# A change to a kernel

A Trainium2 kernel in Tile for eight cores. Each change is traced through the code before it is run; then its result is given, and at the end why.

## The inputs

From the reference program:

~~~python
D_MODEL = 1024
BATCH = 1
SEQ = 256
DEPTH = 2
D_CONV = D_MODEL
CONV_GROUPS = 8
SHORT_CONV_K = 3
D_RNN = D_MODEL
RNN_HEADS = 4
RNN_HEAD_DIM = D_RNN // RNN_HEADS
RNN_CONV_K = 4
LRU_C = 8.0
N_BRANCH = 2
D_FF = 2816
D_IN = 3 * D_CONV + 2 * D_RNN + N_BRANCH * D_MODEL
SPLITS = (D_CONV, 2 * D_CONV, 3 * D_CONV, 3 * D_CONV + D_RNN, 3 * D_CONV + 2 * D_RNN)
ALPHA = (2.0 * DEPTH) ** 0.25
BETA = (8.0 * DEPTH) ** -0.25
LN_EPS = 1e-5
kernel_name = "hybrid_shortconv_rglru_macaron_deepnorm"
_drawn_inputs = setup_float32
def setup_float32(seed: int = 0) -> dict:
    key = jax.random.key(0)
    ks = jax.random.split(key, 20)
    f32 = jnp.float32
    nrm = lambda k, shape, scale: jax.random.normal(k, shape, f32) * scale
    x = jax.random.normal(ks[0], (BATCH, SEQ, D_MODEL), f32)
    w_in = nrm(ks[1], (DEPTH, D_MODEL, D_IN), D_MODEL ** -0.5)
    b_merge = nrm(ks[2], (DEPTH, N_BRANCH * D_MODEL), 0.1)
    sc_w = nrm(ks[3], (DEPTH, SHORT_CONV_K, D_CONV), SHORT_CONV_K ** -0.5)
    rc_w = nrm(ks[4], (DEPTH, RNN_CONV_K, D_RNN), RNN_CONV_K ** -0.5)
    rc_b = nrm(ks[5], (DEPTH, D_RNN), 0.02)
    rg_w = nrm(ks[6], (DEPTH, 2, RNN_HEADS, RNN_HEAD_DIM, RNN_HEAD_DIM), RNN_HEAD_DIM ** -0.5)
    rg_b = nrm(ks[7], (DEPTH, 2, D_RNN), 0.1)
    u = jax.random.uniform(ks[8], (DEPTH, D_RNN), f32, 0.9, 0.999)
    s_a = u ** (1.0 / LRU_C)
    a_param = jnp.log(s_a) - jnp.log1p(-s_a)
    w_out_conv = nrm(ks[9], (DEPTH, D_CONV, D_MODEL), D_CONV ** -0.5)
    w_out_rnn = nrm(ks[10], (DEPTH, D_RNN, D_MODEL), D_RNN ** -0.5)
    w_o = nrm(ks[11], (DEPTH, D_MODEL, D_MODEL), BETA * D_MODEL ** -0.5)
    ffn_w1 = nrm(ks[12], (DEPTH, 2, D_MODEL, 2 * D_FF), D_MODEL ** -0.5)
    ffn_w2 = nrm(ks[13], (DEPTH, 2, D_FF, D_MODEL), BETA * D_FF ** -0.5)
    ln_g = 1.0 + nrm(ks[14], (DEPTH, 3, D_MODEL), 0.02)
    ln_b = nrm(ks[15], (DEPTH, 3, D_MODEL), 0.02)
    return {"x": x, "w_in": w_in, "b_merge": b_merge, "sc_w": sc_w, "rc_w": rc_w,
            "rc_b": rc_b, "rg_w": rg_w, "rg_b": rg_b, "a_param": a_param,
            "w_out_conv": w_out_conv, "w_out_rnn": w_out_rnn, "w_o": w_o,
            "ffn_w1": ffn_w1, "ffn_w2": ffn_w2, "ln_g": ln_g, "ln_b": ln_b}
def setup_float32(seed=0):
    import zlib
    import numpy as np
    out = dict(_drawn_inputs(seed))
    spreads = {}
    factors = {'b_merge': 5.035, 'rc_b': 3.927, 'rg_b': 8.0}
    for name, (base, spread) in spreads.items():
        noise = np.random.default_rng([zlib.crc32(name.encode()), seed]).standard_normal(out[name].shape)
        drawn = base * np.exp(spread * noise) if base else spread * noise
        out[name] = __import__('jax').numpy.asarray(drawn.astype(out[name].dtype))
    for name, factor in factors.items():
        out[name] = (out[name] * factor).astype(out[name].dtype)
    return out
def setup_inputs():
    return {k: jnp.asarray(v).astype(jnp.bfloat16) for k, v in setup_float32(0).items()}
~~~

## The kernel

This version passes the check below.

~~~python
import random
from concourse import mybir, bass
from concourse.masks import make_identity
BF = mybir.dt.bfloat16
F32 = mybir.dt.float32
I32 = mybir.dt.int32
ALU = mybir.AluOpType
AF = mybir.ActivationFunctionType
ALL = ("core_a", "core_b", "hbm")
PAIR = ("core_a", "core_b")
G8 = [list(range(8))]
D = 1024
DFF = 2816
FS = DFF // 8
ALPHA = 4.0 ** 0.25
EPS = 1e-5
ALPHA_HI = 1.4140625
MAGIC = float(0x5F3759DF)
C0, C1, C2 = 1.87661283, -1.25212918, 0.37551654
MM = 62
LV = 127
LEAD = 1700
TRIES = 0
class Null:
    def __getattr__(self, name):
        return self
    def __call__(self, *a, **k):
        return Null()
    def __getitem__(self, i):
        return self
    def __setitem__(self, i, v):
        pass
    def __enter__(self):
        return self
    def __exit__(self, *a):
        return False
    def __mul__(self, o):
        return self
    __add__ = __floordiv__ = __mod__ = __mul__
class Mark:
    def __init__(self, eng, fl):
        self.eng, self.fl = eng, fl
    def __getattr__(self, name):
        f = getattr(self.eng, name)
        def call(*a, **k):
            i = f(*a, **k)
            if self.fl.on:
                self.fl.marks.append((self.fl.end, i))
            return i
        return call
class Flow:
    def __init__(self, bias):
        self.bias = bias
        self.seen = []
        self.free = {}
        self.procs = []
        self.ev = {}
        self.n = 0
        self.cur = None
        self.fill = None
        self.on = False
        self.start = 0.0
        self.end = 0.0
        self.marks = []
        self.resv = {}
    def spawn(self, gen, vt=0.0, prio=0, h=None):
        self.n += 1
        c = self.cur
        name = (*c[7], c[8]) if c else (self.n,)
        if c:
            c[8] += 100
        p = [vt, prio, self.n, gen, None, h if h is not None else (c[5] if c else 0), 0.0, name, 0]
        self.procs.append(p)
        self._advance(p)
        self.cur = c
    def _advance(self, p):
        self.cur = p
        try:
            p[4] = next(p[3])
            p[8] += 1
            op = (p[7], p[8])
            self.seen.append(op)
            p[6] = self.bias.get(op, 0.0)
        except StopIteration:
            self.procs.remove(p)
    def fire(self, name, delay=0.0):
        self.ev[name] = self.cur[0] + delay
    def run(self):
        while self.procs:
            best = None
            for p in self.procs:
                r = p[4]
                if r[0] == "wait":
                    if r[1] not in self.ev:
                        continue
                    start = max(p[0], self.ev[r[1]])
                else:
                    start = max(p[0], self.free.get(r[0], 0.0))
                    if r[0] == "DMA" and len(r) > 3:
                        for t in sorted(self.resv.values()):
                            if start + r[1] > t - r[3] and start < t + 700:
                                start = t + 730
                key = (start + p[6], p[1], p[5], p[0], p[2])
                if best is None or key < best[0]:
                    best = (key, start, p)
            assert best is not None, [p[4] for p in self.procs]
            _, start, p = best
            r = p[4]
            if r[0] == "wait":
                p[0] = start
            else:
                eng, dur = r[0], r[1]
                self.start = start
                late = 0
                if eng == "PE" and self.fill:
                    late = self.fill(self.free.get("PE", 0.0), start, dur)
                    dur += late
                self.free[eng] = self.end = start + dur
                p[0] = start + (r[2] + late if len(r) > 2 else dur + 200)
            self._advance(p)
def input_shard_spec():
    return {
        "sc_w": (None, None, ALL),
        "rc_w": (None, None, PAIR),
        "rc_b": (None, PAIR),
        "rg_w": (None, None, PAIR, None, "hbm"),
        "rg_b": (None, None, ALL),
        "a_param": (None, ALL),
        "w_out_conv": (None, None, ALL),
        "w_out_rnn": (None, None, ALL),
        "w_o": (None, ALL, None),
        "ffn_w2": (None, None, ALL, None),
    }
def kernel(tc, ins, outs):
    body(tc, ins, outs[0], Flow(order()), True)
def timed(bias):
    fl = Flow(bias)
    try:
        body(Null(), Null(), Null(), fl, False)
    except AssertionError:
        return 1e9, fl.seen
    return max(fl.free.values()), fl.seen
def order():
    rng = random.Random(1)
    best = {}
    t, seen = timed(best)
    for _ in range(TRIES):
        bias = dict(best)
        for _ in range(rng.choice((1, 1, 2, 4))):
            op = rng.choice(seen)
            if op in bias and rng.random() < 0.5:
                del bias[op]
            else:
                bias[op] = rng.uniform(-350.0, 700.0)
        u, now = timed(bias)
        if u <= t:
            t, best, seen = u, bias, now
    return best
def body(tc, ins, out, fl, real):
    nc = tc.nc
    ds = bass.ds if real else Null()
    pid = nc.sync.partition_id()
    vpid = nc.vector.partition_id()
    gpid = nc.gpsimd.partition_id()
    V, S, P, T = Mark(nc.vector, fl), Mark(nc.scalar, fl), nc.gpsimd, Mark(nc.tensor, fl)
    Sync = mybir.DependencyInfo(mybir.DependencyClass.Sync, mybir.DependencyReason.DATA)
    E = mybir.EngineType
    with tc.sbuf_pool(name="w", bufs=1) as wp, tc.sbuf_pool(name="act", bufs=2) as ap, tc.psum_pool(
        name="ps", bufs=7
    ) as pp, tc.psum_pool(name="warm", bufs=1) as warmp, tc.manual_schedule(engines={E.PE, E.Activation, E.DVE, E.Pool, E.SP}):
        def bank(shape, dt=F32):
            return pp.tile(shape, dt, name="ps", tag="ps")
        wz = wp.tile([128, 512], BF, name="wz")
        V.memset(wz[:], 0.0)
        wps = warmp.tile([128, 512], F32, name="wps")
        cols = []
        def cold(t):
            n = 0
            for at, c in reversed(cols):
                if at <= t - 5100:
                    break
                if at < t - 1700:
                    n += c
            return n < 2900
        def recent(t):
            n = 0
            for at, c in reversed(cols):
                if at <= t - 3400:
                    break
                n += c
            return n
        def keep_warm(free, start, dur):
            t = free
            while t + (430 if cold(t) else 260) < start - 350:
                if recent(t) < 4200:
                    nc.tensor.matmul(wps[:], wz[:, 0:128], wz[:], start=True, stop=True)
                    cols.append((t, 512))
                t += 430 if cold(t) else 260
            cols.append((start + dur / 2, dur / MM * 128))
            return dur * 0.65 if cold(start) else 0
        mm = T.matmul
        def bias(dst, i):
            mm(dst, brow[:, i, :], one[:], start=True, stop=False)
        W1 = {(l, s): wp.tile([128, 2, 8, FS], BF, name=f"w1_{l}{s}") for l in (0, 1) for s in (0, 1)}
        xtok = [W1[1, 1][:, h].rearrange("p k c -> p (k c)")[:, 0:D] for h in (0, 1)]
        xin = ins["x"][0].rearrange("(h p) f -> p h f", p=128)
        nc.sync.dma_start(out=xtok[0], in_=xin[:, 0])
        apar = wp.tile([2, 128], BF, name="apar")
        nc.scalar.dma_start(out=apar[:], in_=ins["a_param"][:, :])
        nc.scalar.dma_start(out=xtok[1], in_=xin[:, 1])
        ident = wp.tile([128, 128], BF, name="ident")
        if real:
            make_identity(nc, ident[:])
        ones = wp.tile([128, 128], BF, name="ones")
        V.memset(ones[:], 1.0 / D)
        al = wp.tile([128, 2, 128], BF, name="al")
        ahi = ALPHA_HI
        V.tensor_scalar(al[:, 0], ident[:], ahi, None, ALU.mult)
        V.tensor_scalar(al[:, 1], ident[:], ALPHA - ahi, None, ALU.mult)
        prm1 = wp.tile([96, 128], BF, name="prm1")
        prm2 = wp.tile([36, 128], BF, name="prm2")
        P.memset(prm2[:], 0.0)
        nc.gpsimd.dma_start(out=prm1[0:48], in_=ins["ln_g"].rearrange("l i (t p) -> (l i t) p", p=128))
        nc.gpsimd.dma_start(out=prm1[48:96], in_=ins["ln_b"].rearrange("l i (t p) -> (l i t) p", p=128))
        nc.gpsimd.dma_start(out=prm2[0:16], in_=ins["rc_w"].rearrange("l i (t p) -> (l i t) p", p=128))
        nc.gpsimd.dma_start(out=prm2[20:26], in_=ins["sc_w"].rearrange("l i p -> (l i) p"))
        brow = wp.tile([128, 4, 128], BF, name="brow")
        P.memset(brow[:], 0.0)
        nc.gpsimd.dma_start(out=brow[0:1], in_=ins["rc_b"].rearrange("l (t p) -> (l t) p", p=128).unsqueeze(0))
        nc.gpsimd.dma_start(out=prm2[28:32], in_=ins["rg_b"].rearrange("l g p -> (l g) p"))
        nc.gpsimd.dma_start(
            out=prm2[32:36],
            in_=ins["b_merge"].rearrange("l (g c) -> (l g) c", g=2)[:, ds(gpid * 128, 128)],
        )
        one = wp.tile([128, 128], BF, name="one")
        V.memset(one[:], 1.0)
        W2, WIN, RG, WOC, WOR, WO = {}, {}, {}, {}, {}, {}
        for l in (0, 1):
            for s in (0, 1):
                W2[l, s] = wp.tile([128, 3, D], BF, name=f"w2_{l}{s}")
                V.memset(W2[l, s][0:32, 2, :], 0.0)
        def load(dur, name, dst, src):
            yield "DMA", dur, dur, 1 if fl.start < 30000 else 500
            i = nc.sync.dma_start(out=dst, in_=src)
            best = None
            for m in reversed(fl.marks):
                if fl.start > 9000 and m[0] <= fl.start - LEAD and (best is None or m[0] > best[0]):
                    best = m
            if best is not None:
                tc.add_manual_dep(i.ins, best[1].ins.name, Sync, reason="pace")
            if name is not None:
                fl.fire(name, 1000)
        def load_ffn(l, s):
            src = ins["ffn_w1"][l, s].rearrange("(k p) c -> p k c", p=128)
            n = 4 if (l, s) == (0, 0) else 2
            for gu in (0, 1):
                for k in range(0, 8, n):
                    yield from load(
                        275 * n,
                        ("w1", l, s, gu, k // 4 * 4) if (k + n) % 4 == 0 else None,
                        W1[l, s][:, gu, k : k + n, :],
                        src[:, k : k + n, ds(pid * FS + gu * DFF, FS)],
                    )
            src2 = ins["ffn_w2"][l, s]
            for k in (0, 1):
                yield from load(790, None, W2[l, s][:, k, :], src2[k * 128 : k * 128 + 128])
            yield from load(600, ("w2", l, s), W2[l, s][32:128, 2, :], src2[256:352])
        def load_mix(l):
            src = ins["w_in"][l].rearrange("(k p) c -> p k c", p=128)
            seg = {}
            WIN[l] = seg
            xr = wp.tile([128, 8, 256], BF, name=f"wxr{l}")
            seg["xe"], seg["xo"] = xr[:, :, 0:128], xr[:, :, 128:256]
            for k in (0, 4):
                yield from load(
                    800,
                    ("xe", l) if k else None,
                    xr[:, k : k + 4, :],
                    src[:, k : k + 4, ds((pid // 2) * 256 + 3 * D, 256)],
                )
            fl.fire(("xo", l), 1000)
            RG[l] = wp.tile([128, 2, 2, 128], BF, name=f"rg{l}")
            for g in (0, 1):
                yield from load(
                    370, ("rg", l) if g else None, RG[l][:, g], ins["rg_w"][l, g, 0].rearrange("(k p) c -> p k c", p=128)
                )
            for n, o in (("c", D), ("v", 2 * D), ("b", 0), ("y", 4 * D), ("ga", 5 * D), ("gb", 6 * D)):
                t = wp.tile([128, 8, 128], BF, name=f"w{n}{l}")
                seg[n] = t[:]
                for k in (0, 4):
                    yield from load(
                        730,
                        (n, l) if k else None,
                        t[:, k : k + 4, :],
                        src[:, k : k + 4, ds(pid * 128 + o, 128)],
                    )
            WOC[l] = wp.tile([128, 8, 128], BF, name=f"woc{l}")
            src = ins["w_out_conv"][l].rearrange("(k p) c -> p k c", p=128)
            for k in (0, 4):
                yield from load(730, ("woc", l) if k else None, WOC[l][:, k : k + 4], src[:, k : k + 4])
            WOR[l] = wp.tile([128, 8, 128], BF, name=f"wor{l}")
            src = ins["w_out_rnn"][l].rearrange("(k p) c -> p k c", p=128)
            for k in (0, 4):
                yield from load(730, ("wor", l) if k else None, WOR[l][:, k : k + 4], src[:, k : k + 4])
            WO[l] = wp.tile([128, D], BF, name=f"wo{l}")
            yield from load(760, ("wo", l), WO[l][:], ins["w_o"][l])
        def loader():
            yield from load_ffn(0, 0)
            yield from load_mix(0)
            yield from load_ffn(0, 1)
            yield from load_ffn(1, 0)
            yield from load_mix(1)
            yield from load_ffn(1, 1)
        A2A, AGX, UA, UB = {}, {}, {}, {}
        for h in (0, 1):
            UA[h] = wp.tile([128, 8, 128], BF, name=f"ua{h}")
            UB[h] = wp.tile([128, 8, 128], BF, name=f"ub{h}")
            for s in (0, 1, 2):
                for g in (0, 1):
                    A2A[s, h, g] = wp.tile([128, 8, 64], BF, name=f"a2a{s}{h}{g}")
                    AGX[s, h, g] = wp.tile([128, 8, 64], BF, name=f"agx{s}{h}{g}")
        shared = [t[:] for d in (A2A, AGX, UA, UB) for t in d.values()]
        sp = wp.tile([128, 2], F32, name="sp")
        tw = wp.tile([128, 1], F32, name="tw")
        cp4 = wp.tile([128, 2], F32, name="cp4")
        X, XHL = {}, {}
        GEN = {0: 0, 1: 0}
        lnp = wp.tile([128, 2, 2, 3, 8], F32, name="lnp")
        chp = wp.tile([128, 36], F32, name="chp")
        hb = wp.tile([128, 8], F32, name="hb")
        DSC = {l: wp.tile([128, 3, 128], BF, name=f"dsc{l}") for l in (0, 1)}
        DRC = {l: wp.tile([128, 2, 4, 128], BF, name=f"drc{l}") for l in (0, 1)}
        CV = {l: wp.tile([128, 2 + 256], BF, name=f"cv{l}") for l in (0, 1)}
        XB = {l: wp.tile([128, 2, 3 + 256], BF, name=f"xb{l}") for l in (0, 1)}
        for l in (0, 1):
            V.memset(CV[l][:, 0:2], 0.0)
            V.memset(XB[l][:, :, 0:3], 0.0)
        def start(h):
            yield "PE", 500, 800
            pt = bank([128, 8, 128], BF)
            for f in range(8):
                T.transpose(pt[:, f, :], xtok[h][:, f * 128 : (f + 1) * 128], ident[:])
            if h:
                pap = bank([128, 2], BF)
                T.transpose(pap[:], apar[:], ident[0:2, 0:2])
                S.activation(sp[:], pap[:], AF.Softplus, scale=-1.0)
                S.activation(tw[:], sp[:, 0:1], AF.Tanh)
                P.tensor_scalar(cp4[:], sp[:], 4.0, None, ALU.mult)
            X[h] = []
            for g in (0, 1):
                yield "V", 330, 330
                xg = ap.tile([128, 8, 64], BF, name=f"x0_{h}{g}", tag="as", bufs=6)
                V.tensor_copy(
                    xg[:].rearrange("p r (f j) -> p f r j", j=16),
                    pt[:, g * 4 : g * 4 + 4, :].rearrange("p f (r j) -> p f r j", j=16),
                )
                X[h].append(xg)
                fl.fire(("x", h, 0, g), 200)
            fl.spawn(start_res(h), fl.cur[0])
            yield from half(h)
        def start_res(h):
            yield "V", 200
            xa = ap.tile([128, 128], BF, name="xb", tag="xb", bufs=4)
            for g in (0, 1):
                V.tensor_copy(
                    xa[:, g * 64 : g * 64 + 64], X[h][g][:, ds(vpid, 1), :].rearrange("p a f -> p (a f)")
                )
            XHL[h] = (xa[:], None)
        def params():
            yield "PE", 250, 500
            pt = bank([128, 128], BF)
            T.transpose(pt[:, 0:36], prm2[:], ident[0:36, 0:36])
            pt1 = bank([128, 128], BF)
            T.transpose(pt1[:, 0:96], prm1[:], ident[0:96, 0:96])
            yield "V", 350
            V.tensor_copy(chp[:], pt[:, 0:36])
            V.tensor_scalar(hb[:], chp[:, 28:36], 0.5, None, ALU.mult)
            V.tensor_copy(lnp[:].rearrange("p a l i t -> p (a l i t)"), pt1[:, 0:96])
            fl.spawn(diags(), fl.cur[0])
        def diags():
            for l in (0, 1):
                if l:
                    yield "wait", ("ua", 0, 0)
                for t in (0, 1):
                    yield "POOL", 1300
                    w = chp[:, l * 8 + t : l * 8 + t + 7 : 2].unsqueeze(2).to_broadcast([128, 4, 128])
                    P.tensor_tensor(DRC[l][:, t], ident[:].unsqueeze(1).to_broadcast([128, 4, 128]), w, ALU.mult)
                if l == 0:
                    fl.fire("par")
                yield "POOL", 1000
                w = chp[:, 20 + l * 3 : 23 + l * 3].unsqueeze(2).to_broadcast([128, 3, 128])
                P.tensor_tensor(DSC[l][:], ident[:].unsqueeze(1).to_broadcast([128, 3, 128]), w, ALU.mult)
        cm = tc.collective(replica_groups=G8, shared_outs=shared, sems=56)
        cc = cm.__enter__()
        sem_i = [0]
        def xchg(dst, src, made, dur, **kw):
            yield "POOL", 100, 450
            fl.resv[id(dst)] = fl.cur[0]
            s = cc.sems[sem_i[0]]
            sem_i[0] += 1
            cc.remote_dma_broadcast_einops(dst[:], src, remote_sem=s, **kw)
            cc.wait_inc(s, 16, acquire=[dst[:]])
            yield "DMA", dur, dur + 400
            fl.resv.pop(id(dst))
        def a2a(dst, src, made):
            return xchg(dst, src, made, 365, rearrange="R p S f -> S p R f")
        def gather(dst, src, made, dur=365):
            return xchg(dst, src, made, dur, repeat="R p f -> S p R f")
        def expect(dst, delay):
            fl.resv[id(dst)] = fl.cur[0] + delay
        def rsqrt(v, y, t, p, dur):
            yield "V", dur, dur + LV
            V.tensor_scalar(y.bitcast(I32), v.bitcast(I32), -0.5, MAGIC, ALU.mult, ALU.add)
            yield "V", dur, dur + LV
            V.tensor_tensor(t, y, y, ALU.mult)
            yield "V", dur, dur + LV
            V.tensor_tensor(t, t, v, ALU.mult)
            yield "V", dur, dur + LV
            V.tensor_scalar(p, t, C2, C1, ALU.mult, ALU.add)
            yield "V", dur, dur + LV
            V.tensor_tensor(t, p, t, ALU.mult)
        def evac(dst, src, scale, eng):
            if eng == "ACT":
                return S.activation(dst, src, AF.Copy, scale=scale)
            return V.tensor_scalar(dst, src, scale, None, ALU.mult)
        def send(s, h, g, po, scale, done):
            expect(A2A[s, h, g], 1100)
            src = ap.tile([128, 8, 4, 16], BF, name="as", tag="as", bufs=6)
            e, dur = ("ACT", 480) if g else ("V", 600)
            yield e, dur
            made = evac(
                src[:].rearrange("p r f j -> p f r j"), po[:].rearrange("p f (r j) -> p f r j", j=16), scale, e
            )
            yield from a2a(A2A[s, h, g], src[:].rearrange("p r f j -> p r (f j)"), made)
            fl.fire(done)
        def spread(s, h, g, src, made, done):
            yield from gather(AGX[s, h, g], src, made)
            fl.fire(done)
        def reduce_ln(l, s, h):
            xh, xl = XHL[h]
            zz = ap.tile([128, 2, 128], BF, name="zz")
            z = ap.tile([128, 8, 16], F32, name="z")
            key = ("zz", l, s, h)
            def part(g):
                c = slice(g * 64, g * 64 + 64)
                sm = bank([128, 64])
                yield "PE", MM, MM
                first = (al[:, 0], xh), (al[:, 1], xh)
                if xl is not None:
                    first = (ident[:], xh), (ident[:], xl)
                for i in (0, 1):
                    mm(sm[:], first[i][0], first[i][1][:, c], start=(i == 0), stop=False)
                yield "wait", ("a2a", l, s, h, g)
                yield "PE", 8 * MM / 2, 8 * MM / 2 + 200
                for r in range(8):
                    mm(sm[:], ident[:], A2A[s, h, g][:, r, :], start=False, stop=(r == 7))
                yield "ACT", 105, 105
                S.activation(zz[:, 1, c], sm[:], AF.Square)
                yield "ACT", 105, 105
                S.copy(zz[:, 0, c], sm[:])
                fl.fire((*key, g), 200)
                yield "ACT", 105, 0
                S.copy(z[:].rearrange("p f j -> p (f j)")[:, c], sm[:])
            fl.spawn(part(0), fl.cur[0])
            fl.spawn(part(1), fl.cur[0])
            st = bank([128, 2, 16])
            for g in (0, 1):
                yield "wait", (*key, g)
                yield "PE", 4 * 25, 300 if g else 100
                for f in range(4 * g, 4 * g + 4):
                    mm(st[:], ones[:], zz[:, :, f * 16 : f * 16 + 16], start=(f == 0), stop=(f == 7))
            expect(AGX[s, h, 0], 2700)
            mu2 = ap.tile([128, 16], F32, name="mu2")
            yield "ACT", 64, 210
            S.activation(mu2[:], st[:, 0], AF.Square)
            v = ap.tile([128, 16], F32, name="v")
            yield "V", 85, 0
            V.scalar_tensor_tensor(v[:], st[:, 1], EPS, mu2[:], ALU.add, ALU.subtract)
            mu = ap.tile([128, 16], F32, name="mu")
            yield "V", 80, 210
            V.tensor_copy(mu[:], st[:, 0])
            g = lnp[:, 0, l, s, :].unsqueeze(2).to_broadcast([128, 8, 16])
            b = lnp[:, 1, l, s, :].unsqueeze(2).to_broadcast([128, 8, 16])
            zc = ap.tile([128, 8, 16], F32, name="zc")
            zg = ap.tile([128, 8, 16], F32, name="zg")
            yield "POOL", 870, 0
            P.tensor_tensor(zc[:], z[:], mu[:].unsqueeze(1).to_broadcast([128, 8, 16]), ALU.subtract)
            P.tensor_tensor(zg[:], zc[:], g, ALU.mult)
            zg_at = fl.free["POOL"] + 200
            y = ap.tile([128, 16], F32, name="y")
            t = ap.tile([128, 16], F32, name="t")
            pq = ap.tile([128, 16], F32, name="pq")
            yield from rsqrt(v[:], y[:], t[:], pq[:], 85)
            yield "V", 85, 85 + LV
            V.scalar_tensor_tensor(y[:], t[:], C0, y[:], ALU.add, ALU.mult)
            fl.cur[0] = max(fl.cur[0], zg_at)
            zn = ap.tile([128, 8, 16], F32, name="zn")
            xb = ap.tile([128, 8, 16], BF, name="xb", bufs=4)
            GEN[h] += 1
            for g in (0, 1):
                f = slice(g * 4, g * 4 + 4)
                yield "V", 135, 135
                V.tensor_tensor(zn[:, f], zg[:, f], y[:].unsqueeze(1).to_broadcast([128, 4, 16]), ALU.mult)
            for g in (0, 1):
                f = slice(g * 4, g * 4 + 4)
                yield "V", 135, 135
                made = V.tensor_tensor(xb[:, f], zn[:, f], b[:, f], ALU.add)
                fl.spawn(
                    spread(s, h, g, xb[:, f].rearrange("p f j -> p (f j)"), made, ("x", h, GEN[h], g)), fl.cur[0] + 200
                )
            fl.spawn(next_res(h, zn, b), fl.cur[0] + 200, 2)
            X[h] = [AGX[s, h, 0], AGX[s, h, 1]]
        def next_res(h, zn, b):
            xr = ap.tile([128, 8, 16], F32, name="xr")
            rh = ap.tile([128, 8, 16], BF, name="rh")
            rl = ap.tile([128, 8, 16], BF, name="rl")
            yield "POOL", 400, 400
            P.tensor_tensor(xr[:], zn[:], b, ALU.add)
            yield "POOL", 300, 300
            P.tensor_scalar(xr[:], xr[:], ALPHA, None, ALU.mult)
            yield "POOL", 300, 300
            P.tensor_copy(rh[:], xr[:])
            yield "POOL", 400, 400
            P.tensor_tensor(rl[:], xr[:], rh[:], ALU.subtract)
            XHL[h] = (rh[:].rearrange("p f j -> p (f j)"), rl[:].rearrange("p f j -> p (f j)"))
        def xk(x, k):
            return x[k // 4][:, :, k % 4 * 16 : k % 4 * 16 + 16]
        def mm8(dst, w, x, first=True):
            for k in range(8):
                i = mm(dst, w(k), xk(x, k), start=(first and k == 0), stop=(k == 7))
        def up(l, s, h, gu, ps, x):
            w1 = W1[l, s]
            fl.cur[1] = 1
            for kc in (0, 4):
                yield "wait", ("w1", l, s, gu, kc)
                yield "wait", ("x", h, GEN[h], kc // 4)
                for m, o in enumerate((0, 128, 224)):
                    yield "PE", 4 * MM, 4 * MM
                    for k in range(kc, kc + 4):
                        mm(
                            ps[:, m, :],
                            w1[:, gu, k, o : o + 128],
                            xk(x, k),
                            start=(k == 0 and m == 0),
                            stop=(k == 7 and m == 2),
                        )
            fl.cur[1] = 0
        def ffn(l, s, h, ls):
            x = X[h]
            w2 = W2[l, s]
            key = ("ffn", l, s, h)
            pg = bank([128, 3, 128])
            yield from up(l, s, h, 0, pg, x)
            sg = ap.tile([128, 3, 128], F32, name="sg")
            hh = ap.tile([128, 3, 128], BF, name="hh")
            def silu():
                th = sg
                yield "ACT", 371
                S.activation(th[:], pg[:], AF.Tanh, scale=0.5)
                yield "V", 469
                V.scalar_tensor_tensor(sg[:], th[:], 1.0, pg[:], ALU.add, ALU.mult)
                fl.fire(key + ("sg",))
            fl.spawn(silu(), fl.cur[0] + 250)
            pu = bank([128, 3, 128])
            yield from up(l, s, h, 1, pu, x)
            fl.spawn(gate_all(key, hh, sg, pu), fl.cur[0] + 250)
            po = [bank([128, 4, 128]), bank([128, 4, 128])]
            yield "wait", ("w2", l, s)
            expect(A2A[ls, h, 0], 2300)
            for g in (0, 1):
                for k in range(3):
                    yield "wait", key + (k,)
                    yield "PE", 4 * MM, 4 * MM
                    for f in range(4):
                        c = (g * 4 + f) * 128
                        mm(
                            po[g][:, f, :],
                            w2[:, k, c : c + 128],
                            hh[:, k, :],
                            start=(k == 0 and f == 0),
                            stop=(k == 2 and f == 3),
                        )
                fl.spawn(send(ls, h, g, po[g], 0.25, ("a2a", l, ls, h, g)), fl.cur[0] + 200)
            yield from reduce_ln(l, ls, h)
        def gate_all(key, hh, sg, pu):
            yield "wait", key + ("sg",)
            for m in range(3):
                yield "V", 200
                V.tensor_tensor(hh[:, m], sg[:, m], pu[:, m, :], ALU.mult)
                fl.fire(key + (m,))
        HLAST = {}
        def rnn(l, h):
            x = X[h]
            xb = XB[l]
            t0 = h * 128
            px = bank([128, 2, 128])
            fl.cur[1] = 1
            yield "wait", ("xe", l)
            for kc in (0, 4):
                yield "wait", ("x", h, GEN[h], kc // 4)
                for i, n in enumerate(("xe", "xo")):
                    yield "PE", 4 * MM, 4 * MM
                    for k in range(kc, kc + 4):
                        mm(
                            px[:, i, :],
                            WIN[l][n][:, k, :],
                            xk(x, k),
                            start=(i == 0 and k == 0),
                            stop=(i == 1 and k == 7),
                        )
            fl.cur[0] += 250
            fl.fire(("inproj", l, h))
            fl.cur[1] = 0
            yield "ACT", 260
            S.copy(xb[:, :, 3 + t0 : 131 + t0], px[:])
            if h == 0:
                fl.fire(("xb", l))
            else:
                yield "wait", ("xb", l)
            yield "wait", "par"
            pc = bank([128, 2, 128])
            yield "PE", 10 * MM, 10 * MM + 250
            for t in (0, 1):
                bias(pc[:, t, :], l * 2 + t)
                for i in range(4):
                    k = mm(pc[:, t, :], DRC[l][:, t, i, :], xb[:, t, t0 + i : t0 + i + 128], start=False, stop=(i == 3))
            xc = ap.tile([128, 2, 128], BF, name="xc")
            yield "ACT", 264
            S.copy(xc[:], pc[:])
            yield "wait", ("rg", l)
            pg = bank([128, 2, 128])
            yield "PE", 4 * MM, 4 * MM + 200
            for g in (1, 0):
                for k in (0, 1):
                    mm(pg[:, 1 - g, :], RG[l][:, g, k, :], xc[:, k, :], start=(k == 0), stop=(k == 1))
            th = ap.tile([128, 2, 128], F32, name="thg")
            for i in (0, 1):
                yield "ACT", 251, 0
                if i == 0:
                    thr_at = fl.cur[0] + 251 + 150
                c = l * 2 + 1 - i
                S.activation(th[:, i], pg[:, i, :], AF.Tanh, scale=0.5, bias=hb[:, c : c + 1])
            fl.cur[0] = thr_at
            thi = th[:, 1]
            arg = ap.tile([128, 128], F32, name="arg")
            yield "V", 256, 256 + 150
            V.tensor_scalar(arg[:], th[:, 0], cp4[:, l : l + 1], cp4[:, l : l + 1], ALU.mult, ALU.add)
            tl = ap.tile([128, 128], F32, name="tl")
            yield "ACT", 200, 200
            S.activation(tl[:], arg[:], AF.Tanh)
            e2 = ap.tile([128, 128], F32, name="e2")
            yield "ACT", 200, 200
            S.activation(e2[:], arg[:], AF.Exp, scale=-2.0)
            a = ap.tile([128, 128], F32, name="a")
            yield "ACT", 200, 0
            S.activation(a[:], arg[:], AF.Exp, scale=-1.0)
            fl.cur[0] += 200
            gi = ap.tile([128, 128], F32, name="gi")
            yield "V", 135, 0
            V.tensor_scalar(gi[:], thi, 0.5, 0.5, ALU.mult, ALU.add)
            m2 = ap.tile([128, 128], F32, name="m2")
            yield "V", 200, 200 + LV
            V.scalar_tensor_tensor(m2[:], e2[:], 1.0, tl[:], ALU.add, ALU.mult)
            if h == 0:
                V.memset(m2[:, 0:1], 1.0)
            vq = ap.tile([128, 128], F32, name="vq")
            y = ap.tile([128, 128], F32, name="ym")
            own = xc[:, ds(gpid % 2, 1), :].rearrange("p a f -> p (a f)")
            def gated():
                yield "POOL", 420, 420
                P.tensor_tensor(vq[:], m2[:], own, ALU.mult)
                yield "POOL", 420, 420
                P.tensor_tensor(vq[:], vq[:], gi[:], ALU.mult)
                yield "wait", ("y0", l, h)
                yield "POOL", 420, 600
                P.tensor_tensor(vq[:], vq[:], y[:], ALU.mult)
                fl.fire(("q", l, h))
            t = ap.tile([128, 128], F32, name="tm")
            pq = ap.tile([128, 128], F32, name="pm")
            fl.spawn(gated(), fl.cur[0] + 80)
            r = rsqrt(m2[:], y[:], t[:], pq[:], 200)
            yield next(r)
            yield next(r)
            fl.fire(("y0", l, h), 80)
            yield from r
            bb = ap.tile([128, 128], F32, name="bb")
            yield "wait", ("q", l, h)
            yield "V", 200, 200 + LV
            V.scalar_tensor_tensor(bb[:], t[:], C0, vq[:], ALU.add, ALU.mult)
            hs = ap.tile([128, 128], F32, name="hs")
            if h:
                yield "wait", ("hs", l)
            yield "V", 320
            V.tensor_tensor_scan(hs[:], a[:], bb[:], 0.0 if h == 0 else HLAST[l][:, 127:128], ALU.mult, ALU.add)
            HLAST[l] = hs
            if h == 0:
                fl.fire(("hs", l))
            ub = ap.tile([128, 128], BF, name="ubs")
            yield "wait", ("gl", l, h)
            yield "V", 200
            made = V.scalar_tensor_tensor(ub[:], hs[:], 0.5, GL[h][:], ALU.mult, ALU.mult)
            yield from gather(UB[h], ub[:], made, 730)
            fl.fire(("ub", l, h))
        GL, TG = {}, {}
        def conv(l, h):
            x = X[h]
            cv = CV[l]
            t0 = h * 128
            yield "wait", ("inproj", l, h)
            fl.cur[0] -= 250
            pcv = bank([128, 4, 128])
            for i, n in enumerate(("c", "v", "b", "y")):
                yield "wait", (n, l)
                yield "PE", 8 * MM, 8 * MM
                mm8(pcv[:, i, :], lambda k: WIN[l][n][:, k, :], x)
            fl.spawn(conv2(l, h, pcv), fl.cur[0] + 250, 0)
            pga = bank([128, 2, 128])
            tgab = ap.tile([128, 2, 128], F32, name="tgab")
            for i, n in enumerate(("ga", "gb")):
                yield "wait", (n, l)
                yield "PE", 8 * MM, 8 * MM
                mm8(pga[:, i, :], lambda k: WIN[l][n][:, k, :], x)
            fl.cur[0] += 200
            for i in (0, 1):
                yield "ACT", 251, 251
                c = 4 + l * 2 + i
                S.activation(tgab[:, i], pga[:, i, :], AF.Tanh, scale=0.5, bias=hb[:, c : c + 1])
            TG[h] = tgab
            fl.fire(("tg", l, h))
        def conv2(l, h, pcv):
            cv = CV[l]
            t0 = h * 128
            csb = ap.tile([128, 2, 128], F32, name="csb")
            yield "ACT", 160
            S.copy(csb[:, 0], pcv[:, 0, :])
            yield "V", 200
            V.tensor_tensor(cv[:, 2 + t0 : 130 + t0], csb[:, 0], pcv[:, 1, :], ALU.mult)
            if h == 0:
                fl.fire(("cv", l))
            else:
                yield "wait", ("cv", l)
            yield "ACT", 160, 0
            S.copy(csb[:, 1], pcv[:, 2, :])
            pc = bank([128, 128])
            expect(UA[h], 1100)
            yield "PE", 3 * MM, 3 * MM + 250
            for i in range(3):
                k = mm(pc[:], DSC[l][:, i, :], cv[:, t0 + i : t0 + i + 128], start=(i == 0), stop=(i == 2))
            ua = ap.tile([128, 128], BF, name="uas")
            yield "V", 200
            made = V.tensor_tensor(ua[:], csb[:, 1], pc[:], ALU.mult)
            fl.spawn(send_ua(l, h, ua, made), fl.cur[0], 0)
            yb = pcv[:, 3, :]
            y2 = ap.tile([128, 128], F32, name="y2")
            yield "ACT", 200
            S.activation(y2[:], yb, AF.Square)
            yield "V", 200
            V.scalar_tensor_tensor(y2[:], y2[:], 1.0 / 0.044715, yb, ALU.add, ALU.mult)
            tg = ap.tile([128, 128], F32, name="tg")
            yield "ACT", 200
            S.activation(tg[:], y2[:], AF.Tanh, scale=0.7978845608028654 * 0.044715)
            gl = ap.tile([128, 128], F32, name="gl")
            yield "V", 200
            V.scalar_tensor_tensor(gl[:], tg[:], 1.0, yb, ALU.add, ALU.mult)
            GL[h] = gl
            fl.fire(("gl", l, h))
        def send_ua(l, h, ua, made):
            yield from gather(UA[h], ua[:], made, 730)
            fl.fire(("ua", l, h))
        def mixer(l, h):
            fl.spawn(conv(l, h), fl.cur[0], 2)
            me = fl.cur
            yield from rnn(l, h)
            py = bank([128, 2, 128])
            mmt = ap.tile([128, 2, 128], F32, name="mm")
            for i, (w, u, n, wn) in enumerate(((WOC[l], UA[h], "ua", "woc"), (WOR[l], UB[h], "ub", "wor"))):
                yield "wait", (n, l, h)
                yield "wait", (wn, l)
                yield "PE", 8 * MM, 8 * MM
                for r in range(8):
                    k = mm(py[:, i, :], w[:, r, :], u[:, r, :], start=(r == 0), stop=(r == 7))
            yield "wait", ("tg", l, h)
            fl.cur[0] += 250
            yield "V", 330
            V.scalar_tensor_tensor(mmt[:], TG[h][:], 1.0, py[:], ALU.add, ALU.mult)
            m = ap.tile([128, 128], BF, name="m")
            expect(A2A[1, h, 0], 1700)
            yield "V", 200
            V.tensor_tensor(m[:], mmt[:, 0], mmt[:, 1], ALU.add)
            yield "wait", ("wo", l)
            po = [bank([128, 4, 128]), bank([128, 4, 128])]
            for g in (0, 1):
                yield "PE", 4 * MM, 4 * MM
                for f in range(4):
                    c = (g * 4 + f) * 128
                    mm(po[g][:, f, :], WO[l][:, c : c + 128], m[:], start=True, stop=True)
                fl.spawn(send(1, h, g, po[g], 0.5, ("a2a", l, 1, h, g)), fl.cur[0] + 200)
            yield from reduce_ln(l, 1, h)
        def half(h):
            for l in (0, 1):
                yield from ffn(l, 0, h, 0)
                yield from mixer(l, h)
                yield from ffn(l, 1, h, 2)
            for k, e in ((0, "ACT"), (1, "V")):
                yield "wait", ("x", h, GEN[h], k)
                pt = bank([128, 4, 128], BF)
                xf = ap.tile([128, 4, 128], BF, name=f"xf{k}", tag="sg", bufs=2)
                yield "V", 200
                V.tensor_copy(
                    xf[:].rearrange("p f (r j) -> p f r j", j=16), X[h][k][:].rearrange("p r (f j) -> p f r j", j=16)
                )
                yield "PE", 4 * MM, 4 * MM
                for f in range(4):
                    T.transpose(pt[:, f, :], xf[:, f, :], ident[:])
                yield e, 480, 0
                ot = ap.tile([128, 512], BF, name="ot", tag="as", bufs=6)
                (S.copy if e == "ACT" else V.tensor_copy)(ot[:], pt[:].rearrange("p f t -> p (f t)"))
                (nc.sync if h == 0 or k else nc.scalar).dma_start(
                    out=out[0, h * 128 : h * 128 + 128, k * 512 : k * 512 + 512], in_=ot[:]
                )
        fl.fill = keep_warm
        fl.free["PE"] = 800.0
        fl.on = True
        fl.spawn(loader(), 3000.0, prio=1)
        fl.spawn(params(), 11200.0)
        for h in (0, 1):
            fl.spawn(start(h), 3050.0 + 900 * h, h=h)
        fl.run()
        cm.__exit__(None, None, None)
~~~

## The check

Each version is built for the chip and then run in the instruction-level simulator with its race detector on. The run must end, and the outputs must be finite and agree with the reference within bounds. A version can fail by a data race, a semaphore race, a deadlock, NaN or inf, wrong values, a read of memory that it has not written, or a refusal by the build. The simulator fills memory that was never written with NaN and refuses most reads of bytes that still belong to an earlier tile. Tile gives a tile its slot at its first write; tiles of one tag take their slots in the order in which the code first writes them, while other ready work may be reordered; a deadlock over slots is found when the kernel is built. The race detector takes semaphore waits and drains, with what follows from them, as order. Queue order serves between TensorE's matmuls and transposes, except in the row-tile case below; on another engine it does not order a compute instruction's write after an earlier compute instruction's read, whatever the distance. It also counts as data races, when nothing orders them, two engines on one PSUM bank and 32-partition quadrant, reads included; two matmuls from different row tiles of one tiling mode into one bank and quadrant; and two Pool instructions in which different Q7 cores both read or both write the same 16 partitions, the cores being counted from each operand's start partition. A wait on an engine's compute instruction covers its earlier compute instructions. Most reads of SBUF or PSUM bytes last written under another tensor's name are refused, padding included.

## Change 1, to the kernel above

~~~diff
--- before.py
+++ after.py
@@ -20,7 +20,7 @@
 MM = 62
 LV = 127
 LEAD = 1700
-TRIES = 0
+TRIES = 3000
 class Null:
     def __getattr__(self, name):
         return self
@@ -366,6 +366,7 @@
                     xa[:, g * 64 : g * 64 + 64], X[h][g][:, ds(vpid, 1), :].rearrange("p a f -> p (a f)")
                 )
             XHL[h] = (xa[:], None)
+            fl.fire(("res", h, 0))
         def params():
             yield "PE", 250, 500
             pt = bank([128, 128], BF)
@@ -437,12 +438,14 @@
             yield from gather(AGX[s, h, g], src, made)
             fl.fire(done)
         def reduce_ln(l, s, h):
-            xh, xl = XHL[h]
+            res = ("res", h, GEN[h])
             zz = ap.tile([128, 2, 128], BF, name="zz")
             z = ap.tile([128, 8, 16], F32, name="z")
             key = ("zz", l, s, h)
             def part(g):
                 c = slice(g * 64, g * 64 + 64)
+                yield "wait", res
+                xh, xl = XHL[h]
                 sm = bank([128, 64])
                 yield "PE", MM, MM
                 first = (al[:, 0], xh), (al[:, 1], xh)
@@ -508,9 +511,9 @@
                 fl.spawn(
                     spread(s, h, g, xb[:, f].rearrange("p f j -> p (f j)"), made, ("x", h, GEN[h], g)), fl.cur[0] + 200
                 )
-            fl.spawn(next_res(h, zn, b), fl.cur[0] + 200, 2)
+            fl.spawn(next_res(h, GEN[h], zn, b), fl.cur[0] + 200, 2)
             X[h] = [AGX[s, h, 0], AGX[s, h, 1]]
-        def next_res(h, zn, b):
+        def next_res(h, gen, zn, b):
             xr = ap.tile([128, 8, 16], F32, name="xr")
             rh = ap.tile([128, 8, 16], BF, name="rh")
             rl = ap.tile([128, 8, 16], BF, name="rl")
@@ -523,6 +526,7 @@
             yield "POOL", 400, 400
             P.tensor_tensor(rl[:], xr[:], rh[:], ALU.subtract)
             XHL[h] = (rh[:].rearrange("p f j -> p (f j)"), rl[:].rearrange("p f j -> p (f j)"))
+            fl.fire(("res", h, gen))
         def xk(x, k):
             return x[k // 4][:, :, k % 4 * 16 : k % 4 * 16 + 16]
         def mm8(dst, w, x, first=True):
@@ -773,12 +777,12 @@
             yield from rnn(l, h)
             py = bank([128, 2, 128])
             mmt = ap.tile([128, 2, 128], F32, name="mm")
-            for i, (w, u, n, wn) in enumerate(((WOC[l], UA[h], "ua", "woc"), (WOR[l], UB[h], "ub", "wor"))):
+            for i, (ws, us, n, wn) in enumerate(((WOC, UA, "ua", "woc"), (WOR, UB, "ub", "wor"))):
                 yield "wait", (n, l, h)
                 yield "wait", (wn, l)
                 yield "PE", 8 * MM, 8 * MM
                 for r in range(8):
-                    k = mm(py[:, i, :], w[:, r, :], u[:, r, :], start=(r == 0), stop=(r == 7))
+                    k = mm(py[:, i, :], ws[l][:, r, :], us[h][:, r, :], start=(r == 0), stop=(r == 7))
             yield "wait", ("tg", l, h)
             fl.cur[0] += 250
             yield "V", 330
~~~

### Trace

1. Hunks, in order.
 - `TRIES = 3000`: `order()` now runs a random search, and the emission order of every engine may change. It touches no shape, but it can affect the slots of the `act` tags and of `ps` through first-write order.
 - `start_res`: adds `fl.fire(("res", h, 0))`, a Python event with no chip semaphore.
 - `reduce_ln`: `XHL[h]` is read later, inside `part`, after `yield "wait", res`.
 - `next_res`: gains `gen` and fires `("res", h, gen)`. Its spawn passes `GEN[h]`.
 - `mixer`: `WOC`, `UA`, `WOR`, `UB` are passed as dicts and indexed inside the loop.

2. Does the search run at all? `timed` builds the body on `Null` objects. The earlier version already called `timed(best)` once, since `t, seen = timed(best)` stands before the loop. New expressions under `Null` are `ws[l][:, r, :]` and `us[h][:, r, :]`: `ws[l]` is a real dict lookup returning a tile, and `Null.__getitem__` serves the rest. Only `AssertionError` is caught, so a `KeyError` in any trial would stop the build. Dict reads, among them:
 - `XHL[h]`: after the res wait.
 - `WOC[l]`: after `("woc", l)`, fired in `load` after the dict entry is set.
 - `WO[l]`: after `("wo", l)`.
 - `RG[l]`: after `("rg", l)`.
 - `WIN[l][n]`: after `(n, l)` or `("xe", l)`.
 - `TG[h]`, `GL[h]`, `HLAST[l]`: after `tg`, `gl`, `hs`.

 These listed reads are closed by waits, which need `r[1] in self.ev`.

3. Is the real run in the order the search chose? Op names are `(p[7], p[8])`, built from spawn counts, and `random.Random(1)` is fixed. `resv` uses `id(dst)` only as a key and sorts values. The order is therefore reproduced, and alike on all cores. `sem_i` then gives exchange number n the same semaphore everywhere. Exchanges: 3 stages × 2 halves × 2 groups × 2 layers = 24 a2a, 24 gathers of AGX, 8 of UA/UB, total 56, which equals `sems=56`.

4. Res events by hand. First trip, h=0: `GEN[0]` is 0, `res = ("res", 0, 0)`, fired by `start_res(0)` after `XHL[0] = (xa[:], None)`. Then `GEN` becomes 1 and `next_res(h, 1, ...)` fires `("res", 0, 1)`. The second `reduce_ln` reads `GEN` as 1 and waits on it. In the sixth, `GEN` is 5, fired by the fifth `next_res`. The sixth `next_res` fires 6, which nobody awaits. Can `XHL[h]` be overwritten before `part` reads it? The next writer is spawned after both `(*key, g)` events, each fired after its part's matmuls. The matmul reads of `rh` and `rl` are thus emitted after their writes, and Tile makes the semaphores.

5. Which reads are protected only by modelled time? Biases run from -350 to 700 and alter the choice among ready ops.
 - `lnp`, `chp`, `hb` come from `params`, spawned at 11200 with PE, then V near 12000. The first reader of `lnp` is `P.tensor_tensor(zg[:], zc[:], g, ALU.mult)` of the first LN. Loads of `w1` and `w2` for stage 0 end near 9600 and fire near 10600; the down matmuls, evacuation (600), POOL, DMA, sums and statistics follow, putting that read near 15500. Two full biases, 1400, stay inside the margin of about 3000, unless V is busy without a gap.
 - `DRC[0]` is closed by `yield "wait", "par"`.
 - `DRC[1]` follows `("ua", 0, 0)`, while `rnn(1, ...)` comes after two further FFN stages with their exchanges; the margin is many microseconds.
 - `DSC[0]` is issued one POOL op after `par`, and its reader, `conv2`, follows the `c`, `v`, `b` and `y` projections.
 - `cp4` comes from `start(1)`, near 4000, far ahead of the first `rnn`.

6. The closest unguarded pair is `z`. In `part`, `fl.fire((*key, g), 200)` comes before `yield "ACT", 105, 0` and the copy into `z`. The POOL op then reads `z[:]` with no event for that copy. Let T be the fire. Main reaches PE at T+200, ACT at T+500, V at T+710, V at T+795, POOL near T+1005. The copy is ready at T, and with bias 700 its key is T+700, so in isolation it still precedes POOL. Inversion needs ACT occupied by the other half for about 300 or more beyond T with a bias near the top, or POOL near -350. There are 12 such group-1 copies. If one inverted, half of `z` would be read unwritten, a case for G. The model charges nothing for a late copy, so the search is not steered away from it. The question stays open, at low probability for each instance.

7. Slots. `ps` has 7 banks and `Flow` does not count them. A build deadlock needs eight tiles first-written and not yet finished at some point of the emission order. In FFN a half holds `pg`, `pu`, then `po` twice. In reduction it holds `sm` twice and `st`, with `po` until evacuated. In the mixer it holds one of `px`/`pc`/`pg`, plus `pcv`, `pga` and the `pc` of `conv2`: 4. Reduction with `sm`, `sm`, `st` against a full mixer is 7, which just fits. With both `po` still unevacuated it would be `po`, `po`, `sm`, `sm` + 4 = 8. The `po` banks leave within about 800 of the last down matmul, while the other half takes several PE microseconds to open all four. `st` opens only after both squares, when the first `sm` is usually gone. Eight is possible, not shown.

8. Other tags. `as` has 6: four `xg`, then `src`. The seventh tile needs one of the first six released; the readers of the first `xg` are `up` and `start_res(0)`. Those are emitted near 4000 to 8000, and the seventh comes after 11000. `rh` and `rl` have 2: each half keeps one generation, and its reader in `part` is emitted before its successor. `hs` has 2: the third write, for layer 1, follows the scan of half 1 in layer 0 by a long way. `xb` has 4, and two per half suffice.

9. Shared buffers under reordering. `UA[h]` is overwritten for l=1 only by a core that has received this core's `A2A[1, h]` of l=0. That send depends on `m`, which depends on the `py` matmuls that read `UA`. `A2A` and `AGX` follow like chains through data, not emission time, so a bias cannot break them.

10. Weighing. The new events and deferred lookups are sound, and no certain fault was found. Two places depend on what order the search settles on: the eighth PSUM bank (D), met at build, and the late `z` copy (G). The riskiest new access is the residual matmul through `XHL[h]`, closed by `yield "wait", res`. The Trainium skill does not say what order results, so the forecast is a narrow pass, with D the likeliest failure.

Verdict before the run: it passes the check (chance of passing: 55 in 100).

### Result

The version read memory that it had not written, or went out of bounds.

~~~text
concourse.bass_interp.WorkerFailure: Worker process crashed during simulation: 1 (exit code 1), 2 (exit code 1), 3 (exit code 1), 4 (exit code 1), 5 (exit code 1), 6 (exit code 1), 7 (exit code 1), 8 (exit code 1)
Worker 1 raised RuntimeError: Attempt to read data for sbuf tensor z_444 (id: 83) accessed memory that's partially uninitialized
(The other workers' errors are in this exception's `raised`, and on stderr.)
~~~

## Trying a fix

Step 6 of the trace found it: the message's `z_444` (id 83) is the LN tile `z`, whose copy in `part` has no event for the Pool read that makes `zc`. `TRIES = 3000` let biases emit that read first; worker 1 stopped on partly unwritten bytes.

~~~diff
--- before.py
+++ after.py
@@ -347,4 +347,5 @@
                 S.activation(tw[:], sp[:, 0:1], AF.Tanh)
                 P.tensor_scalar(cp4[:], sp[:], 4.0, None, ALU.mult)
+                fl.fire("cp4")
             X[h] = []
             for g in (0, 1):
@@ -378,4 +379,5 @@
             V.tensor_scalar(hb[:], chp[:, 28:36], 0.5, None, ALU.mult)
             V.tensor_copy(lnp[:].rearrange("p a l i t -> p (a l i t)"), pt1[:, 0:96])
+            fl.fire("prm")
             fl.spawn(diags(), fl.cur[0])
         def diags():
@@ -387,9 +389,9 @@
                     w = chp[:, l * 8 + t : l * 8 + t + 7 : 2].unsqueeze(2).to_broadcast([128, 4, 128])
                     P.tensor_tensor(DRC[l][:, t], ident[:].unsqueeze(1).to_broadcast([128, 4, 128]), w, ALU.mult)
-                if l == 0:
-                    fl.fire("par")
+                fl.fire(("par", l))
                 yield "POOL", 1000
                 w = chp[:, 20 + l * 3 : 23 + l * 3].unsqueeze(2).to_broadcast([128, 3, 128])
                 P.tensor_tensor(DSC[l][:], ident[:].unsqueeze(1).to_broadcast([128, 3, 128]), w, ALU.mult)
+                fl.fire(("dsc", l))
         cm = tc.collective(replica_groups=G8, shared_outs=shared, sems=56)
         cc = cm.__enter__()
@@ -465,4 +467,5 @@
                 yield "ACT", 105, 0
                 S.copy(z[:].rearrange("p f j -> p (f j)")[:, c], sm[:])
+                fl.fire(("z", l, s, h, g), 200)
             fl.spawn(part(0), fl.cur[0])
             fl.spawn(part(1), fl.cur[0])
@@ -487,4 +490,7 @@
             zc = ap.tile([128, 8, 16], F32, name="zc")
             zg = ap.tile([128, 8, 16], F32, name="zg")
+            yield "wait", ("z", l, s, h, 0)
+            yield "wait", ("z", l, s, h, 1)
+            yield "wait", "prm"
             yield "POOL", 870, 0
             P.tensor_tensor(zc[:], z[:], mu[:].unsqueeze(1).to_broadcast([128, 8, 16]), ALU.subtract)
@@ -622,5 +628,5 @@
             else:
                 yield "wait", ("xb", l)
-            yield "wait", "par"
+            yield "wait", ("par", l)
             pc = bank([128, 2, 128])
             yield "PE", 10 * MM, 10 * MM + 250
@@ -647,4 +653,5 @@
             fl.cur[0] = thr_at
             thi = th[:, 1]
+            yield "wait", "cp4"
             arg = ap.tile([128, 128], F32, name="arg")
             yield "V", 256, 256 + 150
@@ -747,4 +754,5 @@
             S.copy(csb[:, 1], pcv[:, 2, :])
             pc = bank([128, 128])
+            yield "wait", ("dsc", l)
             expect(UA[h], 1100)
             yield "PE", 3 * MM, 3 * MM + 250
~~~

Both copies into `z` now fire events that the Pool read waits for, under any bias. Events also close `lnp`, `hb`, `DRC[1]`, `DSC` and `cp4`, until now ordered by modelled time alone; none of these waits forms a cycle. The added waits enter `seen`, so the search draws another order. The seven PSUM banks, which `Flow` does not count, remain the main risk, but the previous order did build, which favours a pass. Chance of passing: 72 in 100.

The patched version passed the check.

The run confirms the waits on both copies into `z`; the patched version was not run on a chip. It cures the fault: its waits rule out orders that place Pool's read before a copy, or one of the other guarded reads before its write. The hunks for `DSC`, `DRC[1]` and `cp4` are not proven singly. "Until now ordered by modelled time alone" is false for `hb` in `rnn`, behind `"par"`, and for `cp4` in half 1, whose own process writes it in `start(1)` before it reaches `rnn`. The load of `W1[1, 1]` over `xtok` still lacks an event after the transposes.

## Why change 1 failed

Tile derives dependencies from the order in which the code emits accesses, so a read emitted first has no write to wait for. With no bias the copy's key is T, its ready time, and it went first; `TRIES = 0` protected it by that alone. A chip would be harmed too: the subtraction would take whatever the slot held.

The trace in hindsight. Step 6 found the right pair, called it a case for G, then priced it wrongly. It says "with bias 700 its key is T+700, so in isolation it still precedes POOL". That freezes the copy's start at T. `run` recomputes `start = max(p[0], self.free.get(r[0], 0.0))` at every choice. With a bias above 500, `mu2` (key T+500) goes first and holds ACT to T+564; the bias is then added again, which gives T+1264 for a bias of 700, behind POOL at T+1005. No second half and no negative POOL bias are needed; any bias above 500 suffices when the engines are otherwise idle, which is 200 of the 1050 range. The step rightly noted that the search is not steered away, yet `if u <= t` also keeps neutral biases over 3000 trials, so "low probability" was unsupported.

Step 5 made the same slip for `lnp`. It counts each bias once and names only V as possibly busy, though the first operation of `params` asks for PE, where every rival moves its start again. The wait on `"prm"` in the patched version closes that read; the runs do not show whether it was ever early. The step also lists `chp` and `hb` without exception among reads protected only by modelled time: `diags`, which reads `chp`, is spawned after the copy that writes it, and the read of `hb` in `rnn` is behind `"par"`.

Step 10 ranked the eighth bank of step 7 first. Change 1 reached the simulator, and a deadlock over slots is found at the build, so its order has none; nor has that of the patched version. Step 7 is also wrong that `st` opens only after both squares: its first matmuls wait for `(*key, 0)` alone, so only group 0's square and copy need come before them.

To carry over. When a change turns on a search over emission order, require for every two accesses whose order matters, a write over an earlier read included, that one process's own order, a spawn or a chain of events fixes which is emitted first; and recompute a delayed operation's start after each rival on its engine, as the scheduler does, before calling a margin safe.
